# A change to a kernel

A Trainium2 kernel in Tile. Each change is traced through the code before it is run; then its result is given, and at the end why.

## The inputs

From the reference program:

~~~python
D_MODEL = 1024
BATCH = 1
SEQ = 256
DEPTH = 1
HEAD_DIM = 64
HEADS_DIFF = 4
HEADS_MOBA = 8
N_HEADS_TOTAL = HEADS_DIFF + HEADS_MOBA
DIFF_WIDTH = HEADS_DIFF * 2 * HEAD_DIM
MOBA_WIDTH = HEADS_MOBA * HEAD_DIM
MIX_WIDTH = DIFF_WIDTH + MOBA_WIDTH
IN_PROJ_WIDTH = 3 * MIX_WIDTH
DIFF_Q_BLOCK = 128
MOBA_BLOCK = 256
MOBA_TOPK = 3
MOBA_Q_CHUNK = 16
NUM_BUCKETS = 32
MAX_DISTANCE = 2048
N_GROUPS = 4
EXPERTS_PER_GROUP = 8
N_EXPERTS = N_GROUPS * EXPERTS_PER_GROUP
EXPERTS_PER_TOKEN = 2
EXPERT_HIDDEN = 256
DISPATCH_CHUNK = 256
RMS_EPS = 1e-6
NEG_INF = -1e30
kernel_name = 'hybrid_diffattn_moba_hier_moe'
_drawn_inputs = setup_inputs
def setup_inputs(seed: int = 0) -> dict:
    key = jax.random.key(seed)
    ks = jax.random.split(key, 20)
    f32 = jnp.float32
    def nrm(k, shape, scale):
        return jax.random.normal(k, shape, f32) * scale
    def gain(k, shape):
        return 1.0 + 0.05 * jax.random.normal(k, shape, f32)
    return {
        'x': nrm(ks[0], (BATCH, SEQ, D_MODEL), 1.0),
        'norm1_g': gain(ks[1], (DEPTH, D_MODEL)),
        'w_in': nrm(ks[2], (DEPTH, D_MODEL, IN_PROJ_WIDTH), D_MODEL ** -0.5),
        'diff_q_g': gain(ks[3], (DEPTH, HEAD_DIM)),
        'diff_k_g': gain(ks[4], (DEPTH, HEAD_DIM)),
        'lambda_q1': nrm(ks[5], (DEPTH, HEAD_DIM), 0.1),
        'lambda_k1': nrm(ks[6], (DEPTH, HEAD_DIM), 0.1),
        'lambda_q2': nrm(ks[7], (DEPTH, HEAD_DIM), 0.1),
        'lambda_k2': nrm(ks[8], (DEPTH, HEAD_DIM), 0.1),
        'diff_sub_g': gain(ks[9], (DEPTH, 2 * HEAD_DIM)),
        'moba_q_g': gain(ks[10], (DEPTH, HEAD_DIM)),
        'moba_k_g': gain(ks[11], (DEPTH, HEAD_DIM)),
        'rel_bias': nrm(ks[12], (NUM_BUCKETS, N_HEADS_TOTAL), 0.5),
        'w_out': nrm(ks[13], (DEPTH, MIX_WIDTH, D_MODEL), MIX_WIDTH ** -0.5),
        'norm2_g': gain(ks[14], (DEPTH, D_MODEL)),
        'router_group': nrm(ks[15], (DEPTH, D_MODEL, N_GROUPS), D_MODEL ** -0.5),
        'router_expert': nrm(ks[16], (DEPTH, N_GROUPS, D_MODEL, EXPERTS_PER_GROUP), D_MODEL ** -0.5),
        'w_gate': nrm(ks[17], (DEPTH, N_EXPERTS, D_MODEL, EXPERT_HIDDEN), D_MODEL ** -0.5),
        'w_up': nrm(ks[18], (DEPTH, N_EXPERTS, D_MODEL, EXPERT_HIDDEN), D_MODEL ** -0.5),
        'w_down': nrm(ks[19], (DEPTH, N_EXPERTS, EXPERT_HIDDEN, D_MODEL), EXPERT_HIDDEN ** -0.5),
    }
def setup_inputs(seed=0):
    import zlib
    import numpy as np
    out = dict(_drawn_inputs(seed))
    spreads = {}
    factors = {'lambda_q1': 8.0, 'moba_q_g': 3.675, 'moba_k_g': 3.434}
    for name, (base, spread) in spreads.items():
        noise = np.random.default_rng([zlib.crc32(name.encode()), seed]).standard_normal(out[name].shape)
        drawn = base * np.exp(spread * noise) if base else spread * noise
        out[name] = __import__('jax').numpy.asarray(drawn.astype(out[name].dtype))
    for name, factor in factors.items():
        out[name] = (out[name] * factor).astype(out[name].dtype)
    return out
~~~

## The kernel

This version passes the check below. Parts that the changes do not touch are left out, as marked.

~~~python
from contextlib import ExitStack
import numpy as np
import concourse.bass as bass
import concourse.tile as tile
from concourse import mybir
from concourse._compat import with_exitstack
F32 = mybir.dt.float32
F32R = mybir.dt.float32r
BF16 = mybir.dt.bfloat16
I32 = mybir.dt.int32
U32 = mybir.dt.uint32
AF = mybir.ActivationFunctionType
ALU = mybir.AluOpType
AX = mybir.AxisListType
PSUM = bass.MemoryType.PSUM
DRAM = bass.MemoryType.DRAM
P = 128
S = 256
D = 1024
NC = S // P
KC = D // P
HD = 64
E = 32
HID = 256
CAP = 32
EPS = 1e-6
LAMBDA_INIT = 0.8 - 0.6 * float(np.exp(-0.3 * 0))
RING = 16
SPLIT = 4
LATE, LATE2 = 4, 2
SLOTS = RING + LATE + LATE2
CUTS = (0,256,512,768,896,1024)
OVER_E = 28
OVER_AT = 16 + 3 * OVER_E + 2
A_COLS = {}
# ... lines 36 to 40 left out
A_KEPT = A_COLS["lam"][0]
NB = 384
@with_exitstack
def hybrid_layer_kernel(ctx: ExitStack, tc: tile.TileContext, x, w_in, w_out, w_gate, w_up, w_down, smalls, relb, out):
    nc = tc.nc
    ring = ctx.enter_context(tc.tile_pool(name="ring", bufs=RING))
    per = ctx.enter_context(tc.tile_pool(name="per", bufs=1))
    tiny = ctx.enter_context(tc.tile_pool(name="tiny", bufs=4))
    dram = ctx.enter_context(tc.tile_pool(name="dram", bufs=1, space=DRAM))
    sm = per.tile([P, A_KEPT], F32, name="sm")
    x2 = per.tile([P, NC, D], F32, name="x2")
    rstd = per.tile([P, NC], F32, name="rstd")
    neglam = per.tile([P, 1], F32, name="neglam")
    def col(name, i=None):
        a, b = A_COLS[name]
        return sm[:, a:b] if i is None else sm[:, a + i : a + i + 1]
    ident = col("ident")
# ... lines 58 to 62 left out
    zeros = per.tile([P, P], BF16, name="zeros")
    nc.vector.memset(zeros, 0.0)
    def rows4(w, r0, c0):
        return w[r0 : r0 + 512, c0 : c0 + 512].rearrange("(k p) f -> p k f", p=P)
# ... lines 67 to 84 left out
    tiles = []
# ... lines 86 to 90 left out
    def home(j):
        if j >= 16 + SLOTS:
            return home(j - SLOTS)
        if LATE0 <= j < LATE0 + LATE:
            return "late"
        return "late2" if j >= 16 + RING + LATE else "ring"
    def fill(i, limit=len(units)):
        while len(tiles) < limit:
            j = len(tiles)
            h = home(j)
            if h not in pools:
                return
            cap = size[h] - (3 if h == "ring" and OVER_AT - RING <= i < OVER_AT else 0)
            if len(used[h]) >= cap and used[h][len(used[h]) - cap] >= i:
                return
            src, k, parts = units[j]
            t = pools[h].tile([P, 2048], F32, name=f"u{j}", tag=h)
            tv = t.rearrange("p (k f) -> p k f", k=k)
            for q in range(parts):
                if j == 0:
                    ks = slice(q * k // parts, (q + 1) * k // parts)
                    nc.sync.dma_start(tv[:, ks], src[:, ks])
                    if q == 0:
                        nc.sync.dma_start(x2[:, 1, :], x[P:, :])
                elif j < len(units) - 1:
                    nc.sync.dma_start(tv, src)
                else:
                    for a, b in zip(CUTS, CUTS[1:]):
                        nc.sync.dma_start(tv[:, :, a:b], src[:, :, a:b])
            tiles.append(t)
            used[h].append(j)
    def unit(i):
        fill(i, max(i + 1, early["units"]))
        return tiles[i]
    def rms_scale(ss, n, width, out_ap):
        v = tiny.tile([P, width], F32, name="rv", tag="rv")
        nc.vector.tensor_scalar(v, ss, 1.0 / n, EPS, op0=ALU.mult, op1=ALU.add)
        y0 = tiny.tile([P, width], F32, name="ry", tag="ry")
        nc.scalar.activation(y0, v, AF.Ln)
        nc.scalar.activation(y0, y0, AF.Exp, scale=-0.5)
        t = tiny.tile([P, width], F32, name="rt", tag="rt")
        nc.vector.tensor_tensor(t, y0, y0, op=ALU.mult)
        nc.vector.tensor_tensor(t, t, v, op=ALU.mult)
        nc.vector.tensor_scalar(t, t, -0.5, 1.5, op0=ALU.mult, op1=ALU.add)
        nc.vector.tensor_tensor(out_ap, y0, t, op=ALU.mult)
    mix = ExitStack()
    pm = mix.enter_context(tc.tile_pool(name="pm", bufs=1, side="right"))
    ps = ctx.enter_context(tc.tile_pool(name="ps", bufs=2, space=PSUM))
    with ExitStack() as att:
        pd = att.enter_context(tc.tile_pool(name="pd", bufs=1))
        pa = att.enter_context(tc.tile_pool(name="pa", bufs=1))
        pw = att.enter_context(tc.tile_pool(name="pw", bufs=2))
        xhs = [p.tile([P, KC // 2, S], F32R, name="xh") for p in (pd, pm)]
        xls = [p.tile([P, KC // 2, S], F32R, name="xl") for p in (pd, pm)]
        qT = pa.tile([P, 4, S], F32, name="qT")
        kT = pa.tile([P, 4, S], F32, name="kT")
        rb = pw.tile([33, 12 + NB], F32, name="rb", tag="bias", bufs=3)
        rsb = pw.tile([12, NB], F32, name="rsb", tag="bias", bufs=3)
        rdr = dram.tile([12, NB], F32, name="rdr")
        gks = tiny.tile([P, 2], F32, name="gks", tag="gks", bufs=1)
        gsub = tiny.tile([P, 1], F32, name="gsub", tag="gsub", bufs=1)
        state = {}
        def x_transposed(c):
            if c == 1:
                state["xg"] = pa.tile([P, KC, P], F32, name="xg", tag="vt")
            for q4 in range(2):
                pt = ps.tile([P, 512], F32, name="pt", tag="tr")
# ... lines 158 to 160 left out
                xg = pw.tile([P, 4, P], F32, name="xg", tag="qk", bufs=2) if c == 0 else state["xg"][:, q4 * 4 : q4 * 4 + 4, :]
# ... lines 162 to 168 left out
        def x_norm():
            for c in range(NC):
                sq = (qT if c == 0 else kT).rearrange("p h t -> p (h t)")
                ss = tiny.tile([P, 1], F32, name="ss", tag="ss")
                nc.scalar.activation(sq, x2[:, c, :], AF.Square, accum_out=ss)
                rms_scale(ss, D, 1, rstd[:, c : c + 1])
        def scalars():
            lsc = tiny.tile([P, HD], F32, name="lsc", tag="lsc", bufs=1)
            ls = tiny.tile([P, 2], F32, name="ls", tag="ls", bufs=1)
            for i in range(2):
                a = i * 2 * HD
                nc.vector.tensor_tensor(lsc, lam[:, a : a + HD], lam[:, a + HD : a + 2 * HD], op=ALU.mult)
                nc.vector.tensor_reduce(ls[:, i : i + 1], lsc, axis=AX.X, op=ALU.add)
            nc.scalar.activation(ls, ls, AF.Exp)
            nc.vector.scalar_tensor_tensor(neglam, ls[:, 1:2], -LAMBDA_INIT, ls[:, 0:1], op0=ALU.add, op1=ALU.subtract)
            nc.vector.scalar_tensor_tensor(gks, col("gq"), HD**-0.5, col("gk"), op0=ALU.mult, op1=ALU.mult)
            nc.vector.tensor_scalar(gsub, col("sub"), 1.0 - LAMBDA_INIT, None, op0=ALU.mult)
        def bias_table():
            pb = ps.tile([P, 512], F32, name="pb", tag="tr")
            nc.tensor.matmul(pb[:12, :NB], rb[:, :12], rb[:, 12:], start=True, stop=True)
            nc.vector.tensor_copy(rsb, pb[:12, :NB])
            nc.sync.dma_start(rdr, rsb)
        def bias_loads():
            state["bias"] = [bias_tile(h0, nc.sync) for h0 in (0, 2, 4)]
        def bias_tile(h0, eng):
            t = pw.tile([P, 2, 256], F32, name="bias", tag="bias", bufs=3)
            src = bass.AP(tensor=rdr.tensor, offset=rdr.offset + h0 * NB, ap=[[1, P], [NB, 2], [1, 256]])
            eng.dma_start(t, src)
            return t
        def stage(u, k):
            raw = unit(u)[:, k * 512 : (k + 1) * 512]
            hi = pm.tile([P, 512], F32R, name="hi", tag="hi", bufs=SPLIT)
            lo = pm.tile([P, 512], F32R, name="lo", tag="lo", bufs=SPLIT)
            nc.scalar.activation(hi, raw, AF.Copy)
            (nc.gpsimd if u * 4 + k in () else nc.vector).tensor_tensor(lo, raw, hi.bitcast(F32), op=ALU.subtract)
            return hi, lo
        def product_calls(hls, c, k0, first, last, pp, cols=slice(0, 512)):
            pp = pp[:, : cols.stop - cols.start]
            for kk, (hi, lo) in enumerate(hls):
                half, k = divmod(k0 + kk, KC // 2)
                ah = xhs[half][:, k, c * P : (c + 1) * P]
                al = xls[half][:, k, c * P : (c + 1) * P]
                for i, (a, w) in enumerate(((ah, hi), (al, hi), (ah, lo))):
                    yield lambda a=a, w=w, kk=kk, i=i: nc.tensor.matmul(
                        pp, a, w[:, cols], start=first and kk == 0 and i == 0, stop=last and kk == len(hls) - 1 and i == 2)
        def products(*args):
            for call in product_calls(*args):
                state["mm"] = call()
        def new_pp():
            return [ps.tile([P, 512], F32, name="pp", tag="pp") for _ in range(NC)]
        def post_qk(pps, g):
            ss = tiny.tile([P, NC, 8], F32, name="ssq", tag="ssq")
            raws = []
            for c in range(NC):
                raw = pw.tile([P, 8, HD], F32, name="qk", tag="qk", bufs=2)
# ... lines 224 to 228 left out
            for c in range(NC):
                sq = ps.tile([P, 512], F32, name="sq", tag="lg")
                nc.scalar.activation(sq, raws[c].rearrange("p h d -> p (h d)"), AF.Square)
                nc.vector.tensor_reduce(ss[:, c, :], sq.rearrange("p (h d) -> p h d", h=8), axis=AX.X, op=ALU.add)
            r = tiny.tile([P, NC, 8], F32, name="rq", tag="rq")
# ... lines 234 to 237 left out
        def heads_transposed(raws, dst, gscale):
            for c in range(NC):
                pt = ps.tile([P, 512], F32, name="pt", tag="tr")
                flat = raws[c].rearrange("p h d -> p (h d)")
                for j in range(4):
                    nc.tensor.transpose(pt[:, j * P : (j + 1) * P], flat[:, j * P : (j + 1) * P], ident)
                nc.scalar.activation(
                    dst[:, :, c * P : (c + 1) * P], pt.rearrange("p (j t) -> p j t", j=4), AF.Copy,
                    scale=1.0 if gscale is None else gscale)
        def post_v(pps):
            state["vt"] = dst = pa.tile([P, NC, 512], F32, name="vt", tag="vt")
            for c in range(NC):
                nc.scalar.activation(dst[:, c, :], pps[c], AF.Copy, scale=rstd[:, c : c + 1])
        def backward(ap):
            (ps_, pn), (_, n_) = ap.ap
            return bass.AP(tensor=ap.tensor, offset=ap.offset + n_ - 1, ap=[[ps_, pn], [-1, n_]])
        def step_a(g, hp):
            bt = state["bias"][hp // 2 if g == 0 else 2 + hp]
            lgs = [ps.tile([P, 512], F32, name="lg", tag="lg") for _ in range(2)]
            n = pw.tile([P, 2, 384], F32, name="n", tag="n", bufs=2)
            state[("n", g, hp)] = n
            for c in range(NC):
                nk = (c + 1) * P
                cs = slice(c * P, c * P + nk)
                for m in range(2):
                    r = slice(m * HD, (m + 1) * HD)
                    nc.tensor.matmul(lgs[m][:, cs], qT[r, hp, c * P : (c + 1) * P], kT[r, hp, :nk], start=True, stop=True)
            for c in range(NC):
                nk = (c + 1) * P
                cs = slice(c * P, c * P + nk)
                mn = tiny.tile([P, 2], F32, name="mn", tag="mn")
                s = tiny.tile([P, 2], F32, name="s", tag="s")
                for m in range(2):
                    nc.vector.tensor_tensor_reduce(
                        n[:, m, cs], lgs[m][:, cs], backward(bt[:, hp % 2 if g == 0 else m, :nk]), -1.0, 3.0e38,
                        op0=ALU.add, op1=ALU.min, accum_out=mn[:, m : m + 1])
                    nc.scalar.activation(n[:, m, cs], n[:, m, cs], AF.Exp, bias=mn[:, m : m + 1], scale=-1.0,
                                         accum_out=s[:, m : m + 1])
                rr = tiny.tile([P, 2], F32, name="rr", tag="rr")
# ... lines 277 to 280 left out
                else:
                    nc.vector.tensor_copy(state["rinv"][:, c, hp : hp + 1], rr[:, 0:1])
                    f = tiny.tile([P, 1], F32, name="f", tag="f")
                    nc.vector.scalar_tensor_tensor(f, s[:, 0:1], neglam, rr[:, 1:2], op0=ALU.mult, op1=ALU.mult)
                    nc.vector.scalar_tensor_tensor(n[:, 0, cs], n[:, 1, cs], f, n[:, 0, cs], op0=ALU.mult, op1=ALU.add)
        def step_b(g, hp):
            for m in range(1 if g == 0 else 2):
                pt = ps.tile([P, 512], F32, name="pt", tag="tr")
                for i in range(3):
                    nc.tensor.transpose(pt[:, i * P : (i + 1) * P], state[("n", g, hp)][:, m, i * P : (i + 1) * P], ident)
                w = pw.tile([P, 384], F32, name="wT", tag="wT", bufs=4)
                if m == 0:
                    nc.scalar.activation(w, pt[:, :384], AF.Copy)
                else:
                    nc.vector.tensor_copy(w, pt[:, :384])
                state[("wT", g, hp, m)] = w
        def step_c(g, hp):
            if g == 0:
                w, v, av = state[("wT", 0, hp, 0)], state["vt"], state["av"]
                lo = slice(hp * P, (hp + 1) * P)
                nc.tensor.matmul(av[0][:, lo], w[:, 0:P], v[:, 0, lo], start=True, stop=True)
                nc.tensor.matmul(av[1][:, lo], w[:, P : 2 * P], v[:, 0, lo], start=True, stop=False)
                nc.tensor.matmul(av[1][:, lo], w[:, 2 * P : 3 * P], v[:, 1, lo], start=False, stop=True)
                return
            at = ps.tile([P, 512], F32, name="at", tag="av")
            for kc in range(NC):
                for m in range(2):
                    w = state[("wT", 1, hp, m)]
                    f = hp * P + m * HD
                    nc.tensor.matmul(
                        at[m * HD : (m + 1) * HD, kc * P : S], state["vt"][:, kc, f : f + HD], w[:, kc * S : S + kc * P],
                        start=kc == 0, stop=kc == 1, tile_position=(0, m * HD))
            h, l = xhs[1][:, hp, :], xls[1][:, hp, :]
            nc.scalar.activation(h, at[:, :S], AF.Copy)
            nc.vector.tensor_tensor(l, at[:, :S], h.bitcast(F32), op=ALU.subtract)
        def begin():
            state["av"] = [ps.tile([P, 512], F32, name="av", tag="av") for _ in range(NC)]
            state["rinv"] = tiny.tile([P, NC, 4], F32, name="rinv", tag="rinv")
        def finish():
            r = state["rinv"]
            r2 = tiny.tile([P, NC, 4], F32, name="r2", tag="r2")
            ss = tiny.tile([P, NC, 4], F32, name="ssa", tag="ssa")
            yt = pa.tile([P, NC, 512], F32, name="y", tag="vt")
            state["y"] = ys = []
            for c in range(NC):
                y = yt[:, c, :].rearrange("p (h d) -> p h d", h=4)
                nc.vector.tensor_tensor(
                    y, state["av"][c].rearrange("p (h d) -> p h d", h=4),
                    r[:, c, :].unsqueeze(2).broadcast_to([P, 4, P]), op=ALU.mult)
                nc.scalar.activation(state["av"][c], y.rearrange("p h d -> p (h d)"), AF.Square)
                nc.vector.tensor_reduce(ss[:, c, :], state["av"][c].rearrange("p (h d) -> p h d", h=4), axis=AX.X, op=ALU.add)
                ys.append(y)
            rms_scale(ss.rearrange("p c h -> p (c h)"), 2 * HD, NC * 4, r2.rearrange("p c h -> p (c h)"))
            for c in range(NC):
                nc.vector.tensor_tensor(ys[c], ys[c], r2[:, c, :].unsqueeze(2).broadcast_to([P, 4, P]), op=ALU.mult)
        def transposed():
            for c in range(NC):
                flat = state["y"][c].rearrange("p h d -> p (h d)")
                pt = ps.tile([P, 512], F32, name="pt", tag="tr")
                for j in range(4):
                    nc.tensor.transpose(pt[:, j * P : (j + 1) * P], flat[:, j * P : (j + 1) * P], ident)
                pv = pt.rearrange("p (j t) -> p j t", j=4)
                h = xhs[0][:, :, c * P : (c + 1) * P]
                l = xls[0][:, :, c * P : (c + 1) * P]
                nc.scalar.activation(h, pv, AF.Copy, scale=gsub)
                nc.vector.scalar_tensor_tensor(l, pv, gsub, h.bitcast(F32), op0=ALU.mult, op1=ALU.subtract)
        def keep_warm(n):
            t = ps.tile([P, 512], F32, name="warm", tag="av")
            for _ in range(n):
                nc.tensor.matmul(t, zeros, zeros.unsqueeze(1).broadcast_to([P, 4, P]), start=True, stop=True)
        keep_warm(8)
        x_transposed(0)
# ... lines 353 to 357 left out
        lam = pw.tile([P, 2, 384], F32, name="n", tag="n", bufs=2).rearrange("p m t -> p (m t)")[:, : 4 * HD]
        nc.sync.dma_start(lam, smalls[:, A_KEPT : A_KEPT + 4 * HD])
        def all_units():
            early["units"] = len(units)
        def attention(g, hp):
            return lambda: step_a(g, hp), lambda: step_b(g, hp), lambda: step_c(g, hp)
        (a0, b0, c0), (a1, b1, c1), (a2, b2, c2), (a3, b3, c3) = [attention(0, hp) for hp in range(4)]
        (d0, e0, f0), (d1, e1, f1), (d2, e2, f2), (d3, e3, f3) = [attention(1, hp) for hp in range(4)]
        def more_bias():
            state["bias"].append(bias_tile(2 * len(state["bias"]), nc.gpsimd))
        todo = {
            (0, 1): [bias_table], (0, 2): [bias_loads, all_units], (1, 0): [scalars],
            (3, 0): [begin, a0], (3, 1): [a1, more_bias], (3, 2): [b0, a2], (3, 3): [b1, c0, a3],
            (4, 0): [more_bias, b2, c1], (4, 1): [b3, c2], (4, 2): [c3, finish],
            (5, 1): [d0, more_bias], (5, 2): [d1], (5, 3): [e0, d2],
        }
        ahead, pend = [stage(0, i) for i in range(SPLIT - 2)], None
        def staged(i):
            for j in range(2 * i + SPLIT - 2, 2 * i + SPLIT):
                if j < 64:
                    ahead.append(stage(j // 4, j % 4))
            return [ahead.pop(0) for _ in range(2)]
        for ng, what in enumerate("qkvqkv"):
            g = ng // 3
            pps = new_pp()
            for b in range(4):
                hl = staged(ng * 4 + b)
                if ng == 0 and b == 0:
                    products(hl, 0, 0, True, False, pps[0])
                    x_transposed(1)
                    products(hl, 1, 0, True, False, pps[1])
                else:
                    for c in range(NC):
                        products(hl, c, b * 2, b == 0, b == 3, pps[c])
                if ng == 0 and b == 1:
                    x_norm()
                if b == (1 if ng == 5 else 2) and pend is not None:
                    with tc.issue_after(state["mm"].ins):
                        heads_transposed(*pend)
# ... lines 397 to 401 left out
            if what == "v":
                post_v(pps)
            else:
                pend = post_qk(pps, g), qT if what == "q" else kT, gks[:, g : g + 1] if what == "k" else None
        todo = {(0, 0): [e1, d3], (0, 1): [f0, e2], (1, 0): [f1, e3], (1, 1): [f2, f3]}
        for nh in range(2):
# ... lines 408 to 417 left out
    pools["late"] = ctx.enter_context(tc.tile_pool(name="late", bufs=LATE, reuse_waits="tile"))
    rt = ctx.enter_context(tc.tile_pool(name="rt", bufs=1, reuse_waits="tile"))
    ss2 = rt.tile([P, NC, 3], F32, name="ss2")
    ones = rt.tile([P, P], BF16, name="ones")
    nc.gpsimd.memset(ones, 1.0)
    tri = rt.tile([P, P], BF16, name="tri")
    nc.gpsimd.tensor_copy(tri, col("tri"))
    W = rt.tile([P, NC, E], F32, name="W")
    R1 = rt.tile([P, NC, E], F32, name="R1")
    flag = rt.tile([P, 1], I32, name="flag")
    xr = mix.enter_context(tc.tile_pool(name="xr", bufs=1, reuse_waits="tile"))
    rw = col("router").rearrange("p (k e) -> p k e", k=KC)
    nc.gpsimd.tensor_tensor(rw, rw, col("g2").unsqueeze(2).broadcast_to([P, KC, 40]), op=ALU.mult)
    fill(14)
    pls = [ps.tile([P, 512], F32, name="pl", tag="lg") for _ in range(NC)]
    sel = [{} for _ in range(NC)]
    def small(name, w, dt=F32):
        return rt.tile([P, w], dt, name=name, tag=name, bufs=2)
    def added(c, n0, n, pp):
        for h in range(0, n, 256):
            dst = x2[:, c, n0 + h : n0 + h + 256]
            nc.vector.tensor_tensor(dst, dst, pp[:, h : h + 256], op=ALU.add)
    def turned(c, n0, n, m):
        calls, xTs = [], []
        for h in range(n // m):
            pt = ps.tile([P, 512], F32, name="pt", tag="tr")[:, :m]
            src = x2[:, c, n0 + h * m : n0 + (h + 1) * m]
            dst = xr.tile([P, 2, P], F32, name="xT", tag="xT", bufs=4)
            def call(j, src=src, pt=pt, dst=dst, h=h):
                r = nc.tensor.transpose(pt[:, j * P : (j + 1) * P], src[:, j * P : (j + 1) * P], ident)
                if j == m // P - 1:
                    flat = dst.rearrange("p j t -> p (j t)")[:, :m]
                    if h == 0:
                        nc.vector.tensor_copy(flat, pt)
                    else:
                        nc.scalar.activation(flat, pt, AF.Copy)
                return r
            for j in range(m // P):
                calls.append(lambda j=j, call=call: call(j))
                xTs.append((dst, j))
        return calls, xTs
    def routed(c, n0, xTs):
        for j, (xT, i) in enumerate(xTs):
            k = n0 // P + j
            yield lambda k=k, xT=xT, i=i: nc.tensor.matmul(
                pls[c][:, :40], xT[:, i, :], rw[:, k, :], start=k == 0, stop=k == KC - 1)
    def squared(c, n0, n, pp, part):
        nc.scalar.activation(pp[:, :n], x2[:, c, n0 : n0 + n], AF.Square, accum_out=ss2[:, c, part : part + 1])
    def in_order(*calls):
        for call in calls:
            with tc.issue_after(state["mm"].ins):
                state["mm"] = call()
    def select(c):
        pl, d = pls[c], sel[c]
        gm, gi, pen = small("gm", 8), small("gi", 8, U32), small("pen", 4)
        Lm, em, ei = small("Lm", E), small("em", 8), small("ei", 8, U32)
        oh, mb = small("oh", 2 * E, BF16).rearrange("p (i e) -> p i e", i=2), small("mb", E)
        nc.vector.max(gm, pl[:, 32:40])
        nc.vector.max_index(gi, gm, pl[:, 32:40])
        nc.vector.tensor_tensor(pen, gi[:, 0:1].broadcast_to([P, 4]), col("iota")[:, 0:4], op=ALU.not_equal)
        nc.vector.scalar_tensor_tensor(
            Lm.rearrange("p (g e) -> p g e", g=4), pen.unsqueeze(2).broadcast_to([P, 4, 8]), -1.0e30,
            pl[:, 0:32].rearrange("p (g e) -> p g e", g=4), op0=ALU.mult, op1=ALU.add)
        nc.vector.max(em, Lm)
        nc.vector.max_index(ei, em, Lm)
        nc.vector.tensor_tensor(oh, ei[:, 0:2].unsqueeze(2).broadcast_to([P, 2, E]),
                                col("iota").unsqueeze(1).broadcast_to([P, 2, E]), op=ALU.is_equal)
        d["oh"] = oh
        prk = pl[:, 64 : 64 + E]
        for c2 in range(c + 1):
            for i in range(2):
                nc.tensor.matmul(prk, tri if c2 == c else ones, sel[c2]["oh"][:, i, :],
                                 start=c2 == 0 and i == 0, stop=c2 == c and i == 1)
        nc.vector.tensor_tensor(mb, oh[:, 0, :], oh[:, 1, :], op=ALU.add)
        nc.vector.scalar_tensor_tensor(R1[:, c, :], prk, 1.0, mb, op0=ALU.add, op1=ALU.mult)
        d.update(gm=gm, em=em)
    def token_scale(c):
        sst = small("sst", 1)
        nc.vector.tensor_tensor(sst, ss2[:, c, 0:1], ss2[:, c, 1:2], op=ALU.add)
        if c == 1:
            nc.vector.tensor_tensor(sst, sst, ss2[:, c, 2:3], op=ALU.add)
        rms_scale(sst, D, 1, rstd[:, c : c + 1])
    def weights(c):
        r2, d = rstd[:, c : c + 1], sel[c]
        gm, em, oh = d["gm"], d["em"], d["oh"]
        ngm, gs, ge, ee, w1, w2, wa = (small(n, w) for n, w in (
            ("ngm", 2), ("gs", 1), ("ge", 4), ("ee", 1), ("w1", 1), ("w2", 1), ("wa", E)))
        nc.vector.scalar_tensor_tensor(ngm[:, 0:1], gm[:, 0:1], -1.0, r2, op0=ALU.mult, op1=ALU.mult)
# ... lines 506 to 510 left out
        nc.vector.tensor_tensor(w2, w1, ee, op=ALU.mult)
        nc.vector.tensor_scalar(wa, oh[:, 1, :], w2, None, op0=ALU.mult)
        nc.vector.scalar_tensor_tensor(W[:, c, :], oh[:, 0, :], w1, wa, op0=ALU.mult, op1=ALU.add)
    u = 16
    G = 4
    x2p = x2.rearrange("t c (p k) -> t c k p", k=KC)
    g2p = A_COLS["g2p"][0]
    def places(g, c):
        p = rt.tile([P, G, CAP], F32, name="Pm", tag="Pm", bufs=2)
        r = R1[:, c, g * G : (g + 1) * G].unsqueeze(2).broadcast_to([P, G, CAP])
        it = col("iota1").unsqueeze(1).broadcast_to([P, G, CAP])
        nc.vector.tensor_tensor(p, r, it, op=ALU.is_equal)
        ps_ = rt.tile([P, G * CAP], F32, name="Ps", tag="Ps", bufs=2)
        state["ps"] = nc.vector.tensor_scalar(ps_, p.rearrange("p g s -> p (g s)"), rstd[:, c : c + 1], None, op0=ALU.mult)
        return p, ps_
    def gathered(st, q4, pg, a, b):
        state["xe"] = nc.vector.tensor_tensor(
            st["xe"][:, q4 * 4 : q4 * 4 + 4, a:b], pg.rearrange("p (j t) -> p j t", j=4)[:, :, a:b],
            sm[:, g2p + q4 * 4 : g2p + q4 * 4 + 4].unsqueeze(2).broadcast_to([P, 4, b - a]), op=ALU.mult)
    def prep(g):
        st = {"g": g}
        st["P"] = [places(g, c) for c in range(NC)]
        st["xe"] = ew.tile([P, KC, G * CAP], F32, name="xe", tag="xe", bufs=1)
        for q4 in range(2):
            pg = ps.tile([P, 512], F32, name="pg", tag="tr")
            for j in range(4):
                for c in range(NC):
                    nc.tensor.matmul(pg[:, j * P : (j + 1) * P], x2p[:, c, q4 * 4 + j, :], st["P"][c][1],
                                     start=c == 0, stop=c == NC - 1)
            gathered(st, q4, pg, 0, P)
        return st
    def weighted(st):
        g = st["g"]
        pt = ps.tile([P, 512], F32, name="ptr", tag="tr")
        for c in range(NC):
            q = ew.tile([P, G, CAP], F32, name="Pw", tag="Pw", bufs=2)
            nc.vector.tensor_tensor(q, st["P"][c][0],
                                    W[:, c, g * G : (g + 1) * G].unsqueeze(2).broadcast_to([P, G, CAP]), op=ALU.mult)
            nc.tensor.transpose(pt[:, c * P : (c + 1) * P], q.rearrange("p g s -> p (g s)"), ident)
        if g < E // G - 1:
            st["pT"] = ex.tile([P, S], F32, name="pT", tag="pT")
            st["o"] = ex.tile([P, D], F32, name="oG", tag="oG")
        else:
            t = pools["late"].tile([P, 2048], F32, name="oL", tag="late")
            st["o"], st["pT"] = t[:, :D], t[:, D : D + S]
        nc.scalar.activation(st["pT"], pt[:, :S], AF.Copy)
    def hidden(e, st, after=(None, None)):
        j0 = (e % G) * CAP
        pgu = ps.tile([P, 512], F32, name="pgu", tag="pp")
        for half in range(2):
            wv = unit(place[e][half]).rearrange("p (k f) -> p k f", k=KC)
            for k in range(KC):
                for jj in range(2):
                    j = half * 2 + jj
                    nc.tensor.matmul(
                        pgu[j * 32 : (j + 1) * 32, :P], st["xe"][:, k, j0 : j0 + CAP],
                        wv[:, k, jj * P : (jj + 1) * P], start=k == 0, stop=k == KC - 1, tile_position=(0, j * 32))
            if half == 0 and after[0]:
                after[0]()
        gus = ew.tile([P, P], F32, name="gus", tag="gus", bufs=2)
        nc.scalar.activation(gus, pgu[:, :P], AF.Copy)
        pt = ps.tile([P, 512], F32, name="ptr", tag="tr")
        state["tp"] = nc.tensor.transpose(pt[:, :P], gus, ident)
        sg = ew.tile([P, 2 * CAP], F32, name="sg", tag="sg", bufs=2)
        nc.scalar.activation(sg, pt[:, : 2 * CAP], AF.Silu)
        hT = ew.tile([P, 2, CAP], F32, name="hT", tag="hT", bufs=2)
        nc.vector.tensor_tensor(hT.rearrange("p c s -> p (c s)"), sg, pt[:, 2 * CAP : 4 * CAP], op=ALU.mult)
        if after[1]:
            after[1]()
        return hT
    def down(e, st, hT):
        j0 = (e % G) * CAP
        dv = unit(place[e][2]).rearrange("p (c n) -> p c n", c=2)
        pd = ps.tile([P, 512], F32, name="pd", tag="tr")
        for c in range(2):
            for j in range(4):
                nc.tensor.matmul(pd[j * 32 : (j + 1) * 32, :256], hT[:, c, :], dv[:, c, j * 256 : (j + 1) * 256],
                                 start=c == 0, stop=c == 1, tile_position=(0, j * 32))
        for j in range(4):
            dst = st["o"][j0 : j0 + CAP, j * 256 : (j + 1) * 256]
            if j % 2 == 0:
                nc.scalar.activation(dst, pd[j * 32 : (j + 1) * 32, :256], AF.Copy)
            else:
                nc.vector.tensor_copy(dst, pd[j * 32 : (j + 1) * 32, :256])
    y = []
    def combined(st, c, nh):
        nc.tensor.matmul(y[c][nh], st["pT"][:, c * P : (c + 1) * P], st["o"][:, nh * 512 : (nh + 1) * 512],
                         start=st["g"] == 0, stop=st["g"] == E // G - 2)
        if st["g"] == E // G - 2:
            dst = x2[:, c, nh * 512 : (nh + 1) * 512]
            nc.vector.tensor_tensor(dst, dst, y[c][nh], op=ALU.add)
    def combine(st):
        if not y:
            y.extend([ps.tile([P, 512], F32, name="y", tag=t) for t in ("lg", "av")] for _ in range(NC))
        for c in range(NC):
            for nh in range(2):
                combined(st, c, nh)
    def last(e, st, hT):
        j0 = (e % G) * CAP
        dv = unit(place[e][2]).rearrange("p (c n) -> p c n", c=2)
        def first(j):
            pd = ps.tile([P, 512], F32, name="pd", tag="pp")
            a, b = CUTS[j], CUTS[j + 1]
            for c in range(2):
                nc.tensor.matmul(pd[j0 : j0 + CAP, : b - a], hT[:, c, :], dv[:, c, a:b],
                                 start=c == 0, stop=c == 1, tile_position=(0, j0))
            nc.scalar.activation(st["o"][j0 : j0 + CAP, a:b], pd[j0 : j0 + CAP, : b - a], AF.Copy)
        first(0)
        for j in range(len(CUTS) - 1):
            if j < len(CUTS) - 2:
                first(j + 1)
            cs = slice(CUTS[j], CUTS[j + 1])
            w = CUTS[j + 1] - CUTS[j]
            for c in range(NC):
                py = ps.tile([P, 512], F32, name="py", tag="lg" if c == 0 else "av")
                nc.tensor.matmul(py[:, :w], st["pT"][:, c * P : (c + 1) * P], st["o"][:, cs], start=True, stop=True)
                nc.vector.tensor_tensor(x2[:, c, cs], x2[:, c, cs], py[:, :w], op=ALU.add)
            nc.sync.dma_start(out[:, cs].rearrange("(c p) n -> p c n", p=P), x2[:, :, cs])
    def overflow():
        rv = nc.values_load(flag[0:1, 0:1], min_val=0, max_val=S)
        used["ring"] += [OVER_AT - 1] * 3
        with tc.If(rv > CAP):
            tA = ring.tile([P, 2048], F32, name="tA", tag="ring")
            tW = ring.tile([P, 2048], F32, name="tW", tag="ring")
            tH = ring.tile([P, 2048], F32, name="tH", tag="ring")
            xT = tA.rearrange("p (k t) -> p k t", k=KC)
            xn = tW.rearrange("p (c k t) -> p c k t", c=NC, k=KC)
            for c in range(NC):
                nc.scalar.activation(xn[:, c], x2p[:, c], AF.Copy, scale=rstd[:, c : c + 1])
                for q4 in range(2):
                    pt = ps.tile([P, 512], F32, name="ptr", tag="tr")
                    for j in range(4):
                        nc.tensor.transpose(pt[:, j * P : (j + 1) * P], xn[:, c, q4 * 4 + j, :], ident)
                    nc.vector.tensor_tensor(
                        xT[:, q4 * 4 : q4 * 4 + 4, c * P : (c + 1) * P], pt.rearrange("p (j t) -> p j t", j=4),
                        sm[:, g2p + q4 * 4 : g2p + q4 * 4 + 4].unsqueeze(2).broadcast_to([P, 4, P]), op=ALU.mult)
            hv = tH[:, 0:512].rearrange("p (c t) -> p c t", c=2)
            sv = tH[:, 512:1024].rearrange("p (c t) -> p c t", c=2)
            wo = tH[:, 1024 : 1024 + NC * E].rearrange("p (c e) -> p c e", c=NC)
            wc = tH[:, 1152 : 1152 + NC]
            for c in range(NC):
                nc.vector.scalar_tensor_tensor(wo[:, c, :], R1[:, c, :], CAP + 0.5, W[:, c, :], op0=ALU.is_gt, op1=ALU.mult)
            with tc.For_i(0, E, 1) as ie:
                for i, wsrc in enumerate((w_gate, w_up)):
                    nc.sync.dma_start(tW.rearrange("p (k f) -> p k f", k=KC),
                                      wsrc[bass.ds(ie, 1)].rearrange("a (p k) f -> p (a k) f", p=P))
                    wv = tW.rearrange("p (k f) -> p k f", k=KC)
                    for c in range(2):
                        ph = ps.tile([P, 512], F32, name="ph", tag="pp")
                        for k in range(KC):
                            nc.tensor.matmul(ph[:, :S], wv[:, k, c * P : (c + 1) * P], xT[:, k, :], start=k == 0, stop=k == KC - 1)
                        if i == 0:
                            nc.scalar.activation(sv[:, c, :], ph[:, :S], AF.Silu)
                        else:
                            nc.vector.tensor_tensor(hv[:, c, :], sv[:, c, :], ph[:, :S], op=ALU.mult)
                nc.sync.dma_start(tW.rearrange("p (c n) -> p c n", c=2),
                                  w_down[bass.ds(ie, 1)].rearrange("a (c p) n -> p (a c) n", p=P))
                wv = tW.rearrange("p (c n) -> p c n", c=2)
                for c in range(NC):
                    nc.vector.tensor_copy(wc[:, c : c + 1], wo[:, c, bass.ds(ie, 1)])
                    for nh in range(2):
                        py = ps.tile([P, 512], F32, name="py", tag="tr")
                        for kc in range(2):
                            nc.tensor.matmul(py, hv[:, kc, c * P : (c + 1) * P], wv[:, kc, nh * 512 : (nh + 1) * 512],
                                             start=kc == 0, stop=kc == 1)
                        dst = x2[:, c, nh * 512 : (nh + 1) * 512]
                        nc.vector.scalar_tensor_tensor(dst, py, wc[:, c : c + 1], dst, op0=ALU.mult, op1=ALU.add)
    st = {"g": 0, "P": []}
    for nh, c in ((0, 1), (0, 0), (1, 0)):
        if (nh, c) != (0, 0):
            hls = [h for b in range(2) for h in staged(28 + nh * 2 + b)]
        pp = ps.tile([P, 512], F32, name="pp", tag="pp")
        products(hls, c, 4, True, True, pp)
        added(c, nh * 512, 512, pp)
        turn, xTs = turned(c, nh * 512, 512, 256)
        if nh == 0:
            for call in turn:
                call()
            squared(c, 0, 512, pp, 0)
            for call in routed(c, 0, xTs):
                call()
    ppa, ppb = [ps.tile([P, 512], F32, name="pp", tag="av") for _ in range(2)]
    pa_, pb_ = [list(product_calls(hls, 1, 4, True, True, t, slice(n, n + 256))) for n, t in ((0, ppa), (256, ppb))]
    in_order(*pa_[:6], *turn[:2], *pa_[6:9], *turn[2:], *pa_[9:])
    added(1, 512, 256, ppa)
    squared(0, 512, 512, pp, 1)
    r0 = list(routed(0, 512, xTs))
    turna, xTa = turned(1, 512, 256, 128)
    in_order(*pb_[:4], *r0[:2], *pb_[4:7], *r0[2:], *turna, *pb_[7:])
    added(1, 768, 256, ppb)
    turnb, xTb = turned(1, 768, 256, 128)
    in_order(*routed(1, 512, xTa), *turnb)
    squared(1, 512, 256, ppa, 1)
    in_order(*routed(1, 768, xTb))
    squared(1, 768, 256, ppb, 2)
    pgs = [ps.tile([P, 512], F32, name="pg", tag="av") for _ in range(2)]
    zrhs = zeros.unsqueeze(1).broadcast_to([P, 4, P])
    in_order(*[lambda t=t: nc.tensor.matmul(t, zeros, zrhs, start=True, stop=False) for t in pgs],
             *[lambda: nc.tensor.matmul(pgs[0], zeros, zrhs, start=False, stop=False) for _ in range(3)])
    for c in range(NC):
        select(c)
        token_scale(c)
        st["P"].append(places(0, c))
        if c == 1:
            mix.close()
            ew = ctx.enter_context(tc.tile_pool(name="ew", bufs=2, side="right", reuse_waits="tile"))
            pools["late2"] = ctx.enter_context(tc.tile_pool(name="late2", bufs=LATE2, side="right", reuse_waits="tile"))
            ex = ctx.enter_context(tc.tile_pool(name="ex", bufs=1, reuse_waits="tile"))
            fill(u)
            st["xe"] = ew.tile([P, KC, G * CAP], F32, name="xe", tag="xe", bufs=1)
        for k in range(KC):
            nc.tensor.matmul(pgs[k // 4][:, k % 4 * P : k % 4 * P + P], x2p[:, c, k, :], st["P"][c][1],
                             start=False, stop=c == 1 and k % 4 == 3)
    for a, b in ((0, CAP), (CAP, G * CAP)):
        for q4 in range(2):
            gathered(st, q4, pgs[q4], a, b)
    hT = hidden(0, st)
    with tc.issue_after(state["ps"].ins):
        for c in range(NC):
            weights(c)
    pc = pls[1][:, 128 : 128 + E]
    for c in range(NC):
        for i in range(2):
            nc.tensor.matmul(pc, ones, sel[c]["oh"][:, i, :], start=c == 0 and i == 0, stop=c == NC - 1 and i == 1)
    cm = small("cm", 1)
    with tc.issue_after(state["ps"].ins):
        nc.vector.tensor_reduce(cm, pc, axis=AX.X, op=ALU.max)
        nc.vector.tensor_copy(flag, cm)
    with tc.issue_after(state["xe"].ins):
        weighted(st)
    for g in range(E // G):
        final = g == E // G - 1
        for i in range(G - 2 if final else G):
            e = g * G + i
            if e > 0:
                hT = hidden(e, st)
            if i == 0 and g > 0:
                weighted(st)
            if e == OVER_E:
                overflow()
            if i == G - 1:
                nxt = prep(g + 1)
            down(e, st, hT)
        if final:
            rest = [lambda c=c, nh=nh: combined(before, c, nh) for c in range(NC) for nh in range(2)]
            h0 = hidden(E - 2, st, rest[:2])
            h1 = hidden(E - 1, st)
            with tc.issue_after(state["tp"].ins):
                for f in rest[2:]:
                    f()
            down(E - 2, st, h0)
            last(E - 1, st, h1)
        else:
            if g < E // G - 2:
                combine(st)
            before, st = st, nxt
_OUTS = [((1, 256, 1024), "float32")]
def _bucket_onehot():
    i = np.arange(NB)
    dist = i - 127
    n = np.maximum(dist, 0)
    nf = np.maximum(n, 1).astype(np.float64)
    large = 16 + (np.log(nf / 16) / np.log(2048 / 16) * 16 + 1e-9).astype(np.int64)
    b = np.where(n < 16, n, np.minimum(large, 31))
    oh = np.zeros((33, NB), np.float32)
    oh[b, i] = 1.0
    oh[:, dist < 0] = 0.0
    oh[32, dist < 0] = 1.0
    return oh
def _layout(inputs):
    a = {k: np.asarray(v) for k, v in inputs.items()}
    def pk(v):
        return v.reshape(KC, P).T
    def two(v):
        return np.concatenate([v, v])
    def rows(v):
        return np.broadcast_to(v[None, :], (P, v.shape[0]))
    idx = np.arange(P)
    parts = {
        "ident": np.eye(P, dtype=np.float32),
        "g1": pk(a["norm1_g"][0]),
        "gq": np.stack([two(a["diff_q_g"][0]), two(a["moba_q_g"][0])], 1),
# ... lines 793 to 795 left out
        "g2": pk(a["norm2_g"][0]),
        "g2p": a["norm2_g"][0].reshape(P, KC),
        "tri": (idx[:, None] < idx[None, :]).astype(np.float32),
        "iota": rows(np.arange(E, dtype=np.float32)),
        "iota1": rows(np.arange(1, CAP + 1, dtype=np.float32)),
        "router": np.concatenate(
            [a["router_expert"][0].transpose(1, 0, 2).reshape(D, E), a["router_group"][0], a["router_group"][0]], 1
        ).reshape(KC, P, 40).transpose(1, 0, 2).reshape(P, KC * 40),
    }
    smalls = np.concatenate([parts[n] for n in A_COLS], 1).astype(np.float32, copy=False)
    relb = np.concatenate(
        [np.concatenate([a["rel_bias"], np.full((1, 12), -1e30, np.float32)], 0), _bucket_onehot()], 1)
# ... lines 808 to 811 left out
def kernel(**inputs):
    import concourse.bacc as _bacc
    from concourse.bass_utils import run_bass_kernel_spmd as _run
    nc = _bacc.Bacc("TRN2", target_bir_lowering=False, num_devices=1)
    arrays, args = {}, []
    for name, a in _layout(inputs).items():
        a = np.ascontiguousarray(a)
        arrays[f"in_{name}_dram"] = a
        args.append(nc.dram_tensor(f"in_{name}_dram", a.shape, mybir.dt.from_np(a.dtype), kind="ExternalInput").ap())
    outs = []
    for i, (shape, dtype) in enumerate(_OUTS):
        outs.append(nc.dram_tensor(f"out_{i}_dram", shape, mybir.dt.from_np(np.dtype(dtype)), kind="ExternalOutput").ap())
# ... lines 824 to 828 left out
~~~

## The check

Each version is built for the chip and then run in the instruction-level simulator with its race detector on. The run must end, and the outputs must be finite and agree with the reference within bounds. A version can fail by a data race, a semaphore race, a deadlock, NaN or inf, wrong values, a read of memory that it has not written, or a refusal by the build. The simulator fills memory that was never written with NaN and refuses most reads of bytes that still belong to an earlier tile. Tile gives a tile its slot at its first write; tiles of one tag take their slots in the order in which the code first writes them, while other ready work may be reordered; a deadlock over slots is found when the kernel is built.

## Change 1, to the kernel above

~~~diff
--- before.py
+++ after.py
@@ -447,7 +447,7 @@
                 r = nc.tensor.transpose(pt[:, j * P : (j + 1) * P], src[:, j * P : (j + 1) * P], ident)
                 if j == m // P - 1:
                     flat = dst.rearrange("p j t -> p (j t)")[:, :m]
-                    if h == 0:
+                    if h == 1:
                         nc.vector.tensor_copy(flat, pt)
                     else:
                         nc.scalar.activation(flat, pt, AF.Copy)
@@ -484,10 +484,9 @@
                                 col("iota").unsqueeze(1).broadcast_to([P, 2, E]), op=ALU.is_equal)
         d["oh"] = oh
         prk = pl[:, 64 : 64 + E]
-        for c2 in range(c + 1):
-            for i in range(2):
-                nc.tensor.matmul(prk, tri if c2 == c else ones, sel[c2]["oh"][:, i, :],
-                                 start=c2 == 0 and i == 0, stop=c2 == c and i == 1)
+        in_order(*[lambda c2=c2, i=i: nc.tensor.matmul(
+            prk, tri if c2 == c else ones, sel[c2]["oh"][:, i, :], start=c2 == 0 and i == 0, stop=c2 == c and i == 1)
+            for c2 in range(c + 1) for i in range(2)])
         nc.vector.tensor_tensor(mb, oh[:, 0, :], oh[:, 1, :], op=ALU.add)
         nc.vector.scalar_tensor_tensor(R1[:, c, :], prk, 1.0, mb, op0=ALU.add, op1=ALU.mult)
         d.update(gm=gm, em=em)
@@ -556,25 +555,28 @@
         nc.scalar.activation(st["pT"], pt[:, :S], AF.Copy)
     def hidden(e, st, after=(None, None)):
         j0 = (e % G) * CAP
-        pgu = ps.tile([P, 512], F32, name="pgu", tag="pp")
+        pgu = [ps.tile([P, 512], F32, name="pgu", tag="pp") for _ in range(2)]
+        sg = ew.tile([P, HD], F32, name="sg", tag="sg", bufs=2)
         for half in range(2):
             wv = unit(place[e][half]).rearrange("p (k f) -> p k f", k=KC)
             for k in range(KC):
-                for jj in range(2):
-                    j = half * 2 + jj
+                for j in range(4):
                     nc.tensor.matmul(
-                        pgu[j * 32 : (j + 1) * 32, :P], st["xe"][:, k, j0 : j0 + CAP],
-                        wv[:, k, jj * P : (jj + 1) * P], start=k == 0, stop=k == KC - 1, tile_position=(0, j * 32))
-            if half == 0 and after[0]:
-                after[0]()
-        gus = ew.tile([P, P], F32, name="gus", tag="gus", bufs=2)
-        nc.scalar.activation(gus, pgu[:, :P], AF.Copy)
+                        pgu[half][j * 32 : (j + 1) * 32, :HD], st["xe"][:, k, j0 : j0 + CAP],
+                        wv[:, k, j * HD : (j + 1) * HD], start=k == 0, stop=k == KC - 1, tile_position=(0, j * 32))
+            if half == 0:
+                nc.scalar.activation(sg, pgu[0][:, :HD], AF.Silu)
+                if after[0]:
+                    after[0]()
+        h = ew.tile([P, HD], F32, name="h", tag="h", bufs=2)
+        nc.vector.tensor_tensor(h, sg, pgu[1][:, :HD], op=ALU.mult)
         pt = ps.tile([P, 512], F32, name="ptr", tag="tr")
-        state["tp"] = nc.tensor.transpose(pt[:, :P], gus, ident)
-        sg = ew.tile([P, 2 * CAP], F32, name="sg", tag="sg", bufs=2)
-        nc.scalar.activation(sg, pt[:, : 2 * CAP], AF.Silu)
+        pick = ident.rearrange("p (c m s) -> p m c s", c=2, m=2)
+        for m in range(2):
+            state["tp"] = nc.tensor.matmul(pt[m * HD : (m + 1) * HD, : 2 * CAP], h, pick[:, m],
+                                           start=True, stop=True, tile_position=(0, m * HD))
         hT = ew.tile([P, 2, CAP], F32, name="hT", tag="hT", bufs=2)
-        nc.vector.tensor_tensor(hT.rearrange("p c s -> p (c s)"), sg, pt[:, 2 * CAP : 4 * CAP], op=ALU.mult)
+        nc.scalar.activation(hT.rearrange("p c s -> p (c s)"), pt[:, : 2 * CAP], AF.Copy)
         if after[1]:
             after[1]()
         return hT
@@ -689,26 +691,26 @@
             squared(c, 0, 512, pp, 0)
             for call in routed(c, 0, xTs):
                 call()
-    ppa, ppb = [ps.tile([P, 512], F32, name="pp", tag="av") for _ in range(2)]
+    ppa, ppb, *pgs = [ps.tile([P, 512], F32, name="pp", tag=t) for t in ("pp", "av", "av", "pp")]
     pa_, pb_ = [list(product_calls(hls, 1, 4, True, True, t, slice(n, n + 256))) for n, t in ((0, ppa), (256, ppb))]
     in_order(*pa_[:6], *turn[:2], *pa_[6:9], *turn[2:], *pa_[9:])
     added(1, 512, 256, ppa)
     squared(0, 512, 512, pp, 1)
     r0 = list(routed(0, 512, xTs))
-    turna, xTa = turned(1, 512, 256, 128)
+    turna, xTa = turned(1, 512, 256, 256)
     in_order(*pb_[:4], *r0[:2], *pb_[4:7], *r0[2:], *turna, *pb_[7:])
     added(1, 768, 256, ppb)
-    turnb, xTb = turned(1, 768, 256, 128)
-    in_order(*routed(1, 512, xTa), *turnb)
+    turnb, xTb = turned(1, 768, 256, 256)
+    zrhs = zeros.unsqueeze(1).broadcast_to([P, 4, P])
+    opened = [lambda t=t: nc.tensor.matmul(t, zeros, zrhs, start=True, stop=False) for t in pgs]
+    in_order(opened[0], *routed(1, 512, xTa), *turnb, opened[1])
     squared(1, 512, 256, ppa, 1)
+    select(0)
     in_order(*routed(1, 768, xTb))
     squared(1, 768, 256, ppb, 2)
-    pgs = [ps.tile([P, 512], F32, name="pg", tag="av") for _ in range(2)]
-    zrhs = zeros.unsqueeze(1).broadcast_to([P, 4, P])
-    in_order(*[lambda t=t: nc.tensor.matmul(t, zeros, zrhs, start=True, stop=False) for t in pgs],
-             *[lambda: nc.tensor.matmul(pgs[0], zeros, zrhs, start=False, stop=False) for _ in range(3)])
     for c in range(NC):
-        select(c)
+        if c == 1:
+            select(1)
         token_scale(c)
         st["P"].append(places(0, c))
         if c == 1:
@@ -718,9 +720,14 @@
             ex = ctx.enter_context(tc.tile_pool(name="ex", bufs=1, reuse_waits="tile"))
             fill(u)
             st["xe"] = ew.tile([P, KC, G * CAP], F32, name="xe", tag="xe", bufs=1)
-        for k in range(KC):
-            nc.tensor.matmul(pgs[k // 4][:, k % 4 * P : k % 4 * P + P], x2p[:, c, k, :], st["P"][c][1],
-                             start=False, stop=c == 1 and k % 4 == 3)
+        calls = [lambda k=k, c=c: nc.tensor.matmul(
+            pgs[k // 4][:, k % 4 * P : k % 4 * P + P], x2p[:, c, k, :], st["P"][c][1],
+            start=False, stop=c == 1 and k % 4 == 3) for k in range(KC)]
+        if c == 0:
+            in_order(*calls[:4])
+            held = calls[4:]
+        else:
+            in_order(*held, *calls)
     for a, b in ((0, CAP), (CAP, G * CAP)):
         for q4 in range(2):
             gathered(st, q4, pgs[q4], a, b)
~~~

### Trace

1. Hunks in order.
- `turned`: engine of the `pt` evacuation flips (`h == 1` VectorE, else ScalarE); tags "tr", "xT".
- `select`: the `prk` matmuls go through `in_order`; bank `pls[c]` (tag "lg"), `state["mm"]`.
- `hidden`: two "pp" tiles `pgu`, 64-column slices on four column tiles, `sg` and new `h` as [128, 64], two `pick` matmuls into `pt`, ScalarE copy to `hT`; `gus` removed.
- Tail: `ppa, ppb, pgs` on tags "pp", "av", "av", "pp"; `turned` with m = 256; `opened` matmuls moved; three filler matmuls removed; `select(0)` moved up.
- Gather: for c = 0 the calls k = 4..7 are held until c = 1.

2. `turned`. With n = 512, m = 256, h is 0 or 1, and each `pt` still has one reader. With n = 256, m = 256, h = 0 only: `pt` is [128, 256], j = 0, 1, and at j = 1 ScalarE copies 256 columns into `flat`, which is all of `dst` [128, 2, 128]. `xTs = [(dst,0),(dst,1)]`, so `routed(1, 512, xTa)` gives k = 4, 5 and `routed(1, 768, xTb)` gives k = 6, 7, with `stop` at 7. "xT" tiles drop from eight to six over 4 slots. `turnb` takes the slot of tile 2 (c = 0, nh = 0), read long before. Nothing is unwritten here.

3. Does the old layout of `hT` survive? Before, `gus` row j·32+s held slot s and hidden jj·128+f; after the transpose `hT[p, c, s]` = hidden c·128+p. `down` and `last` read `hT[:, c, :]` against `dv[:, c, ...]` on that layout. Now `pgu[half][j*32+s, f]` = slot s, hidden j·64+f, so `h[j*32+s, f]` is the gated product. `ident.rearrange("p (c m s) -> p m c s", c=2, m=2)` has s = 32 and column c·64+m·32+s. The matmul gives `pt[m*64+f, (c,s)]` = `h[c*64+m*32+s, f]`, so j = 2c+m and hidden = c·128+m·64+f. Trips: c=0, m=0 gives hidden 0..63 on partitions 0..63; c=0, m=1 gives 64..127 on 64..127; c=1, m=1 gives 192..255 on 64..127. That equals c·128+p; the layout is kept. Half 0 remains the `Silu` side.

4. Accumulation in `pgu`. Four groups per bank, on partitions 0, 32, 64, 96, each with `start=k == 0`. The Trainium skill, "PSUM — Partial Sum Buffer", states that a first matmul clears bits over its bank only on the quadrants it writes, and that groups in different quadrants are independent. Each group owns one quadrant. The two `pick` matmuls write quadrants 0–1 and 2–3 with start and stop each, from row tile 0, and together cover `pt[:, :64]` on all 128 partitions before the copy reads it.

5. Operands. `h` is an fp32 [128, 64] SBUF stationary operand; `pick[:, m]` is [128, 2, 32] with steps 64 and 1 inside the row, last column 64+32+31 = 127. `tile_position=(0, m * HD)` matches output start 0 or 64. `tensor_tensor(h, sg, pgu[1][:, :HD])` has one PSUM input. `sg` is written whole by `Silu` from `pgu[0][:, :HD]`; `pgu[0]` and `pgu[1]` are separate banks, so the `Silu` read and half 1's writes do not collide. In `ew`, `sg` stays 256 B, `h` adds 2×256 B, `gus` frees 2×512 B.

6. "pp" slots at the tail (2 slots), by first write: pp₁ (0,1), pp₂ (0,0), pp₃ (1,0), `ppa`, `pgs[1]`, `pgu[0]`, `pgu[1]`. `ppa` needs pp₂ gone; its last access is `squared(c, 0, 512, pp, 0)`, traced earlier. `pgs[1]` needs pp₃ gone; last access `squared(0, 512, 512, pp, 1)`, a ScalarE op waiting only on `added(0, 512, …)`, traced before `opened[1]`. `ppa` ends at `squared(1, 512, 256, ppa, 1)`, so `pgu[0]` of `hidden(0)` takes that slot. `pgu[1]` waits for `pgs[1]`, last read by `gathered(st, 1, pgs[1], CAP, G*CAP)`, which precedes `hidden(0, st)` and needs only the gather matmuls. No cycle forms.

7. "av" slots: `ppb` and `pgs[0]` are live together, two of two. `ppb` is written first (`pb_[:4]`), then `opened[0]`. `opened[0]` stands after `pb_[7:]` and needs the other slot, held by an earlier `at` tile from `step_c`; the callers at lines 408 to 417 are left out, and they precede this code. `y` takes both "av" slots only in `combine`, after `gathered` and `squared(…, ppb, 2)`.

8. "pp" in the expert loop. `hidden(e)` holds both slots: `pgu[0]` ends at `Silu`, `pgu[1]` at the `h` product. `hidden(1)` takes them in that order, as does e = 15. `overflow` runs at e = 28 after `hidden(28)`, whose tiles have had all accessors traced, so `ph` finds slots. In the final group `after[0]` and `after[1]` call `combined`, on `y` tiles of "lg" and "av" only. `last` takes `pd` on "pp" after `hidden(31)`. `h0`, `h1` use both `hT` slots as before.

9. `select(0)` moved. It reads `pls[0][:, 0:40]`, finished by `r0[2:]` (k = 6, 7, stop) in the earlier `in_order`. Its `prk` start clears bits in bank `pls[0]` only, while the open group for k = 6, 7 of chunk 1 sits in `pls[1]`. `select(1)` follows `routed(1, 768, xTb)` and reads `sel[0]["oh"]`, set by `select(0)`. `d["oh"] = oh` precedes the lambdas. The chain `prk` → `routed(1, 768)` points backward in trace order: `oh` needs only `pls[0]`, and `xTb` comes from `turnb`, earlier in the chain. `token_scale(0)` reads `ss2[:, 0, 0:2]`, both written.

10. Gather banks. `opened[t]` writes zeros to all 512 columns with `start=True`, setting every bit; later matmuls with `start=False` add. The removed fillers added zero and carried no needed wait. TensorE order: c0 k0–3 into `pgs[0]`; then c0 k4–7 into `pgs[1]`; c1 k0–3 (stop at 3); c1 k4–7 (stop at 7). The `in_order` chain runs from `opened[1]` unbroken through all of them, unless `state["mm"]` is reset, and only `products` and `in_order` set it. Each stop is last in its bank.

11. Held lambdas. They bind `k=k, c=c`, so `st["P"][0][1]` is read after `places(0, 1)`. "Ps" has `bufs=2`: both tiles stay live, and `prep(1)` comes later. `x2` is in `per`, untouched by `mix.close()`. `hidden(0)` half 1 still fetches through `unit` in the same sequence.

12. Weighing. Indices, accumulation bits and slot orders all close. The riskiest new access is `pgu[1]` of `hidden(0)` needing the slot of `pgs[1]`, closed by the `gathered(st, q4, pgs[q4], a, b)` loop standing before `hT = hidden(0, st)`. Next is the strided `pick[:, m]` operand, in bounds by step 5. A small chance remains that scheduling around the longer `in_order` chains or the `pick` operand is refused at build. The forecast is a pass.

Verdict before the run: it passes the check (chance of passing: 85 in 100).

### Result

The version passed the check.

## Why change 1 passed

A near version failed with a data race:

~~~text
PsumBankConflict: PSUM bank conflict (core 0): PE WRITE(ptr_1760) and the earlier PE WRITE(ptr_1760) both use PSUM bank 3, partitions 0-31, and nothing orders them: the earlier instruction is PE instruction #711 and engine PE is only synchronized with PE instructions through #693. PSUM collision: two Tensor Engine matmuls from different row tiles (stationary operands at SBUF partitions 0 and 64, tiling mode 32x64) write the same PSUM bank quadrant (partitions 0-63 and 0-63) without ordering. The PE array runs different row tiles of one tiling mode concurrently; on trn2 this is NRT error 1004 (PSUM_COLLISION) at 4 or more fp32 columns per matmul and silently wrong sums at 1-2 columns.
[cut]
~~~

From that version to this one:

~~~diff
--- before.py
+++ after.py
@@ -572,9 +572,8 @@
         nc.vector.tensor_tensor(h, sg, pgu[1][:, :HD], op=ALU.mult)
         pt = ps.tile([P, 512], F32, name="ptr", tag="tr")
-        for j in range(4):
-            r = slice(j * 32, (j + 1) * 32)
-            m = j % 2 * HD
-            state["tp"] = nc.tensor.matmul(pt[m : m + HD, j // 2 * CAP : j // 2 * CAP + CAP], h[r], ident[r, r],
-                                           start=True, stop=True, tile_position=(j * 32, m))
+        pick = ident.rearrange("p (c m s) -> p m c s", c=2, m=2)
+        for m in range(2):
+            state["tp"] = nc.tensor.matmul(pt[m * HD : (m + 1) * HD, : 2 * CAP], h, pick[:, m],
+                                           start=True, stop=True, tile_position=(0, m * HD))
         hT = ew.tile([P, 2, CAP], F32, name="hT", tag="hT", bufs=2)
         nc.scalar.activation(hT.rearrange("p c s -> p (c s)"), pt[:, : 2 * CAP], AF.Copy)
~~~

The most fragile place is the step in `hidden` that turns `h` into `hT`. `h` holds four 32-partition strips that must land in two 64-partition halves of one bank, `pt`.

The near version used four matmuls with `h[r]`, `ident[r, r]` and `tile_position=(j * 32, m)`. There j = 0 and j = 2 both have m = 0: stationary operands at partitions 0 and 64, both writing `pt` partitions 0–63, at columns 0–31 and 32–63. That is the pair in the message: two row tiles, one bank quadrant, unordered. By the same count j = 1 and j = 3 share partitions 64–127 (not reported in the printed message).

The rule comes from the message and from the Trainium skill, "PSUM — Partial Sum Buffer", and they agree: different row tiles of one tiling mode may not write one bank quadrant at the same time, and disjoint columns do not help. The page adds that different column tiles on disjoint partitions may use one bank at the same time.

This version keeps it with `tile_position=(0, m * HD)` and the whole `h` as stationary operand. Both matmuls start at row 0 and write partitions 0–63 and 64–127. `pick[:, m]` selects the strips, so `pt[m*64+f, c*32+s]` is `h[c*64+m*32+s, f]`, hidden c·128+p. The four-way `pgu` matmuls also stay at row 0, one quadrant each. The chip: not run.

The trace in hindsight. Steps 3 and 4 decided it: the layout count holds, and step 4 noted that the `pick` matmuls come "from row tile 0" on separate quadrants, though it did not state the collision rule.

Step 2, "drop from eight to six": three calls with n = 512, m = 256 give six "xT" tiles, the last two calls four before and two after, so ten drop to eight. `turnb`, the eighth, follows the fourth, not "tile 2"; the fourth is the second tile of c = 0, nh = 0, read earlier, so the finding stands.

Step 7 rested partly on left-out lines for an earlier slot holder; the holders that step 6 names are all printed. The result settles step 12's doubt: the build accepts `pick` and the longer `in_order` chains.

To carry over. When a change packs several matmuls into one PSUM tile with `tile_position`, list each one's row start, tiling mode and output partitions: two of one tiling mode with different row starts may not share a bank quadrant unordered, even at disjoint columns.
